# Three-part network: S5 and spatial-gating block, sixteen routed experts, attention-recurrence block

A Trainium2 kernel in Tile, and a series of changes to it. Each change is traced through the code, then its result is given.

`program` runs `block1`, `moe` and `block2` in turn, and they share the DRAM tile `k.acc`. In `moe` each of sixteen experts gathers 128 token rows by index, multiplies them on TensorE with weights split into two float32r parts, scales the product by the routing probability and scatter-adds it into `k.acc`. `block2` loads `k.acc` into eight `xs` tiles, normalises and transposes them through matmuls with a diagonal, and forms its projections as seven block products per pair of weight columns. The pool `base` stays open throughout, while `PM` closes before `block2` opens `PQ` and `PS`. Tile orders reads and writes of each tile across engines, and a tag's `bufs` limits how many of its tiles are live at once.

## The inputs

The reference program's inputs, by name, type and shape:

~~~text
x: float32 [1, 1024, 1024]
norm1_g: float32 [1, 1024]
w_in: float32 [1, 1024, 3328]
b_gate: float32 [1, 2048]
gmlp_ln_g: float32 [1, 512]
gmlp_ln_b: float32 [1, 512]
gmlp_w_s: float32 [1, 8, 128, 128]
gmlp_b_s: float32 [1, 8, 128]
s5_lam_re: float32 [1, 2, 16, 64]
s5_lam_im: float32 [1, 2, 16, 64]
s5_log_dt: float32 [1, 2, 16]
s5_b_re: float32 [1, 2, 16, 64, 16]
s5_b_im: float32 [1, 2, 16, 64, 16]
s5_c_re: float32 [1, 2, 16, 16, 64]
s5_c_im: float32 [1, 2, 16, 16, 64]
s5_d: float32 [1, 16, 16]
s5_w_glu: float32 [1, 256, 256]
s5_b_glu: float32 [1, 256]
w_up_a: float32 [1, 512, 1024]
w_up_b: float32 [1, 256, 1024]
w_out: float32 [1, 1024, 1024]
norm2_g: float32 [1, 1024]
w_router: float32 [1, 1024, 16]
w_gate: float32 [1, 16, 1024, 2048]
w_up: float32 [1, 16, 1024, 2048]
w_down: float32 [1, 16, 2048, 1024]
final_g: float32 [1024]
c_2: float32 [1, 1024]
w_mod_2: float32 [1, 1024, 3072]
b_mod_2: float32 [1, 3072]
g_pre_2: float32 [1, 1024]
w_in_2: float32 [1, 1024, 9216]
conv_w_2: float32 [1, 4, 1024]
conv_b_2: float32 [1, 1024]
w_rg_2: float32 [1, 16, 64, 64]
b_rg_2: float32 [1, 1024]
w_ig_2: float32 [1, 16, 64, 64]
b_ig_2: float32 [1, 1024]
lru_lambda_2: float32 [1, 1024]
w_pa_2: float32 [1, 512, 1024]
w_pb_2: float32 [1, 1024, 1024]
w_o_2: float32 [1, 1024, 1024]
g_post_2: float32 [1, 1024]
~~~

## The kernel

This version passes the check below. Parts that the changes do not touch are left out, as marked.

~~~python
import math
import numpy as np
import concourse.bass as bass
import concourse.tile as tile
from concourse import mybir
from contextlib import ExitStack
F32 = mybir.dt.float32
FR = mybir.dt.float32r
BF = mybir.dt.bfloat16
I32 = mybir.dt.int32
AF = mybir.ActivationFunctionType
OP = mybir.AluOpType
AX = mybir.AxisListType
PSUM = bass.MemoryType.PSUM
DRAM = bass.MemoryType.DRAM
ORDER = mybir.DependencyInfo(mybir.DependencyClass.NoSync, mybir.DependencyReason.DATA)
T = 1024
D = 1024
EPS = 1e-6
SM = {}
def _lay(items):
    o = 0
    for n, w in items:
        SM[n] = (o, w)
        o += w
    return o
SMW = _lay([("ident", 128), ("anti", 128), ("ones", 128), ("g1", 8), ("bg", 16), ("bs", 8), ("bglu", 2),
            ("lre", 16), ("lim", 16), ("ldt", 16), ("dsk", 16), ("wr", 128), ("own", 16),
            ("cT", 8), ("bsh", 8), ("bsc", 8), ("gpre", 8), ("g2c", 8), ("fgc", 8)])
SQ = {}
SR = {}
def _lay2(items, at):
    o = 0
    for n, w in items:
        at[n] = (o, w)
        o += w
    return o
SRW = _lay2([("same", 128), ("later", 128), ("before", 128), ("slots", 128), ("cj", 16)], SR)
SQW = _lay2([("mprev", 128), ("mcur", 128), ("mtwo", 128),
             ("cw", 32), ("cb", 8), ("brg", 8), ("big", 8), ("lam", 8)], SQ)
S5W = 16 * 16 * 4
def prep(inp):
# ... lines 43 to 47 left out
    def pieces(w, nk, nc):
        K, N = w.shape
        return w.reshape(K // (128 * nk), nk, 128, N // nc, nc).transpose(3, 0, 2, 1, 4).reshape(N // nc, -1, 128, nk * nc)
# ... lines 51 to 53 left out
    def put(n, v):
        c, w = SM[n]
        sm[:v.shape[0], c:c + w] = v
# ... lines 57 to 77 left out
    def putr(n, v):
        c, w = SR[n]
        sr[:v.shape[0], c:c + w] = v
    sq = np.zeros((128, SQW), f)
    def putq(n, v):
        c, w = SQ[n]
        sq[:v.shape[0], c:c + w] = v
# ... lines 85 to 117 left out
    def blocks(w):
        z = np.zeros((128, 8, 128), f)
        w = w.reshape(8, 2, 64, 64)
        z[:64, :, :64] = w[:, 0].transpose(1, 0, 2)
        z[64:, :, 64:] = w[:, 1].transpose(1, 0, 2)
        return z.reshape(128, 1024)
# ... lines 124 to 138 left out
class K:
    def __init__(s, tc, ins, ctx):
        s.tc, s.nc, s.i, s.ctx = tc, tc.nc, ins, ctx
        s.pp = ctx.enter_context(tc.tile_pool(name="pp", bufs=8, space=PSUM))
        s.dp = ctx.enter_context(tc.tile_pool(name="dp", bufs=1, space=DRAM))
        s.base = ctx.enter_context(tc.tile_pool(name="base", bufs=1))
        s.pool = s.base
        s.n = 0
        s.last = {}
        s.turn = False
        s.wait = None
    def nm(s, p):
        s.n += 1
        return f"{p}{s.n}"
    def ps(s, tag="pa", bufs=4):
        if tag == "pb":
            s.turn = not s.turn
            tag = "pb" if s.turn else "pc"
        elif tag == "p2":
            tag = "pb"
        if tag != "pa":
            bufs = 2
        return s.pp.tile([128, 512], F32, name=s.nm("ps"), tag=tag, bufs=bufs)
    def t(s, shape, tag, bufs=1, dt=F32, pool=None):
        return (pool or s.pool).tile(shape, dt, name=s.nm(tag), tag=tag, bufs=bufs)
    def g(s, tag, bufs=1, dt=F32, pool=None):
        return s.t([128, 1024], tag, bufs, dt, pool)
    NR, NH = 4, 3
    def a(s, dt=FR):
        return s.t([128, 1024], "A", 16, dt, s.base)
    MW = (1152, 1152, 1152, 1040, 1040, 1040)
    def m(s, q, n=1024, dt=F32):
        return s.t([128, s.MW[q]], f"m{q}", 1, dt, s.base)[:, :n]
    def wraw(s, n=1024):
        return s.t([128, n], "wr", s.NR, pool=s.base)
    def wload(s, src, eng=None):
        raw = s.wraw()
        (eng or s.nc.sync).dma_start(raw, src)
        return raw
    def split(s, raw, hi=None, lo=None):
        if hi is None:
            hi = s.g("wh", s.NH, FR, s.base)
            lo = s.g("wl", s.NH, FR, s.base)
        s.nc.scalar.activation(hi, raw, AF.Copy)
        s.nc.vector.tensor_tensor(lo, raw, hi, op=OP.subtract)
        return hi, lo
    def mm(s, out, a, b, start=True, stop=True):
        s._pe(out, s.nc.tensor.matmul(out, a, b, start=start, stop=stop, skip_group_check=True))
    def tr(s, out, a, ident):
        s._pe(out, s.nc.tensor.transpose(out, a, ident))
    def _pe(s, out, x):
        n = out.tensor.name
        if n in s.last:
            s.tc.add_manual_dep(x.ins, s.last[n].ins.name, ORDER, reason="one group of a bank at a time")
        s.last[n] = x
        if s.wait:
            s.tc.add_manual_dep(x.ins, s.wait.ins.name, ORDER, reason="what is surely ready first")
            s.wait = None
        s.pe = x
    def mm3(s, out, ah, al, bh, bl, start, stop):
        mm = s.mm
        mm(out, ah, bh, start=start, stop=False)
        mm(out, ah, bl, start=False, stop=False)
        mm(out, al, bh, start=False, stop=stop)
    def rsqrt(s, v, n, tag, pool=None):
        nc = s.nc
        i = s.t([128, n], tag + "i", 2, I32, pool=pool)
        y = s.t([128, n], tag + "y", 2, pool=pool)
        a = s.t([128, n], tag + "a", 2, pool=pool)
        nc.vector.tensor_scalar(i, v.bitcast(I32), 1, None, op0=OP.arith_shift_right)
        nc.vector.tensor_scalar(y.bitcast(I32), i, -1.0, float(0x5F3759DF), op0=OP.mult, op1=OP.add)
        def times_v(c):
            if n == 1:
                nc.vector.scalar_tensor_tensor(a, y, v, y, op0=OP.mult, op1=OP.mult)
                return
            nc.vector.scalar_tensor_tensor(a, y, c, y, op0=OP.mult, op1=OP.mult)
            nc.vector.tensor_tensor(a, a, v, op=OP.mult)
        times_v(1.0)
        nc.vector.scalar_tensor_tensor(a, a, -10.0 / 3, a, op0=OP.add, op1=OP.mult)
        nc.vector.scalar_tensor_tensor(y, a, 5.0, y, op0=OP.add, op1=OP.mult)
        if n == 1:
            times_v(None)
            nc.vector.tensor_scalar(a, a, -27.0 / 1024, 0.5625, op0=OP.mult, op1=OP.add)
            nc.vector.tensor_tensor(y, a, y, op=OP.mult)
        else:
            times_v(-27.0 / 1024)
            nc.vector.scalar_tensor_tensor(y, a, 0.5625, y, op0=OP.add, op1=OP.mult)
        return y
    def expm1(s, x, n, tag, pool=None):
        v = s.nc.vector
        mk = lambda q, dt=F32: s.t([128, n], tag + q, 1, dt, pool)
        xc, k, r, p, e, ki = mk("x"), mk("k"), mk("r"), mk("p"), mk("e"), mk("ki", I32)
        MAG = 12582912.0
        v.tensor_scalar(xc, x, -87.0, 88.0, op0=OP.max, op1=OP.min)
        v.tensor_scalar(k, xc, 1.0 / math.log(2.0), MAG, op0=OP.mult, op1=OP.add)
        v.tensor_scalar(k, k, MAG, None, op0=OP.subtract)
        v.scalar_tensor_tensor(r, k, -0.693359375, xc, op0=OP.mult, op1=OP.add)
        v.scalar_tensor_tensor(r, k, 2.12194440054690583e-4, r, op0=OP.mult, op1=OP.add)
# ... lines 237 to 245 left out
        return e, p
def bc(ap, axis, n):
    return ap.unsqueeze(axis).to_broadcast(list(ap.shape[:axis]) + [n] + list(ap.shape[axis:]))
Q0, K0, V0, GA0, U0, GL0, MG0 = 0, 1536, 3072, 4608, 5120, 6144, 7168
SCALE = 128.0 ** -0.5
class Mod:
    def __init__(s, k):
        s.k, s.n = k, 0
        c, nc = k.c, k.nc
        s.sc = k.t([128, 8], "msc", pool=k.base)
        nc.scalar.activation(s.sc, c("cT"), AF.Sigmoid)
        nc.vector.tensor_tensor(s.sc, s.sc, c("cT"), op=OP.mult)
        k.gs, k.sh = k.t([128, 8], "mgs", pool=k.base), k.t([128, 8], "msh", pool=k.base)
        k.gpd = k.dp.tile([128, 1024], F32, name="gpd", tag="gpd")
    def step(s, tag):
        k, nc = s.k, s.k.nc
        V = nc.vector
# ... lines 263 to 296 left out
def block2(k, out, dbg=None):
    nc, i, c = k.nc, k.i, k.c
    V, S, SY, GP = nc.vector, nc.scalar, nc.sync, nc.gpsimd
    dbg = dbg or {}
    ident = c("ident")
    MUL, ADD, SUB = OP.mult, OP.add, OP.subtract
    halves = [slice(0, 512), slice(512, 1024)]
    dram = lambda n, shape=(128, 1024): k.dp.tile(list(shape), F32, name=n, tag=n)
    PQ = k.tc.tile_pool(name="PQ", bufs=1)
# ... lines 306 to 309 left out
    PS = k.tc.tile_pool(name="PS", bufs=1)
    k.pool = PS.__enter__()
    rows = lambda tt: slice(tt * 128, (tt + 1) * 128)
    def spread(n, t):
        a = i[n]
        SY.dma_start(t, bass.AP(tensor=a.tensor, offset=a.offset, ap=[[0, 128], [1, 1024]]))
    class Spill:
        def __init__(s, dst):
            s.dst = dst
        def one(s, h, p):
            st = k.t([128, 512], "st", 2)
            S.activation(st, p, AF.Copy)
            SY.dma_start(s.dst[:, halves[h]], st)
        def two(s, h, a, b):
            st = k.t([128, 512], "st", 2)
            V.tensor_tensor(st, a, b, op=ADD)
            SY.dma_start(s.dst[:, halves[h]], st)
    class Keep:
        def __init__(s, dst):
            s.dst = dst
        def one(s, h, p):
            S.activation(s.dst[:, halves[h]], p, AF.Copy)
        def two(s, h, a, b):
            V.tensor_tensor(s.dst[:, halves[h]], a, b, op=ADD)
    class Merge:
        def __init__(s, m, q):
            s.dst, s.gate = yd[m], k.m(q)
            SY.dma_start(s.gate, mgd[8 + m])
            S.activation(s.gate, s.gate, AF.Sigmoid)
        def one(s, h, p):
            st = k.t([128, 512], "st", 2)
            V.tensor_tensor(st, p, s.gate[:, halves[h]], op=MUL)
            SY.dma_start(s.dst[:, halves[h]], st)
        def two(s, h, a, b):
            st = k.t([128, 512], "st", 2)
            V.tensor_tensor(st, a, b, op=ADD)
            V.tensor_tensor(st, st, s.gate[:, halves[h]], op=MUL)
            SY.dma_start(s.dst[:, halves[h]], st)
    hgd = [dram(f"hgd{f}") for f in range(8)]
    hsd = {n: [dram(f"h{n}d{x}") for x in range(2)] for n in ("s1", "s2", "s3", "s4")}
    yd = [dram(f"yd{m}") for m in range(8)]
    gad = [dram(f"gad{j}") for j in range(4)]
# ... lines 352 to 356 left out
    def tick():
        if running and next(running[0], running) is running:
            running.pop(0)
    def ukeep(f):
        u = k.m(5 * (f % 2), 1027)
        GP.memset(u[:, :3], 0.0)
        pending.append(lru(f, u))
        return Keep(u[:, 3:])
    w = lambda c: i["w_in2"][c // 128, 0]
    two = lambda c0, mk, x: tuple((w(c0 + y * 128), lambda y=y: mk(y)) for y in (x, x + 1))
    at = lambda n, g, j: (w(col[n] + g * 512 + j * 128), lambda: Spill(qkv[n, g, j]))
    near = [(at(n, 0, j), at(n, 1, j)) for j in range(4) for n in "qkv"]
    cols = []
    for f in range(0, 8, 2):
        cols += near[f:f + 2] + [two(U0, ukeep, f), two(GL0, lambda x: Spill(sgd[x]), f)]
    cols += near[8:]
    cols += [(at(n, 2, j), at(n, 2, j + 1)) for n in "qkv" for j in (0, 2)]
    cols += [two(GA0, lambda x: Spill(gad[x]), x) for x in (0, 2)]
    cols += [two(MG0, lambda x: Spill(mgd[x]), x) for x in (8, 10, 12, 14, 0, 2, 4, 6)]
    NI = len(cols)
    cols += [tuple((i["w_pb"][m, 0], lambda m=m: Merge(m, (2 + m) % 6)) for m in (x, x + 1)) for x in (0, 2, 4, 6)]
    ops_of = dict(P1="11", P2="12", P3="s4", P4="22", P5="s1", P6="s2", P7="s3")
    ops = {n: ([k.a(), k.a()], [k.a(), k.a()]) for n in ("11", "12", "s1", "22")}
    gops = {}
    def part(n, kk, of=ops):
        sl = slice((kk % 2) * 512, (kk % 2) * 512 + 512)
        return tuple(z[kk // 2][:, sl] for z in of[n])
    TWICE = ("P2",)
    class Pair:
        def __init__(s, n):
            s.o = [mk for _, mk in cols[n]]
            s.t = None
            s.n, s.ops = n, ops if n < NI else gops
            s.raw = [k.wload(src) for src, _ in cols[n]]
        def A(s):
            s.a = k.split(s.raw[0])
        def sums(s, eng=V):
            s.t = k.t([128, 1024], "t12")
            (a0, a1), (b0, b1), (t0, t1) = ((z[:, :512], z[:, 512:]) for z in (*s.raw, s.t))
            eng.tensor_tensor(t0, b0, a0, op=SUB)
            eng.tensor_tensor(t1, b1, t0, op=SUB)
            eng.tensor_tensor(b0, b1, b0, op=SUB)
            eng.tensor_tensor(a1, a1, t1, op=SUB)
        def B(s):
            if not s.t:
                s.sums()
            s.b = k.split(s.t)
        def C(s):
            s.c = k.split(s.raw[1])
        def D(s):
            s.d = k.g("wh", k.NH, FR, k.base), k.g("wl", k.NH, FR, k.base)
            k.split(s.raw[0][:, 512:], s.d[0][:, :512], s.d[1][:, :512])
        def product(s, p, n, w, o, start):
            for kk in range(4):
                cs = slice(o + kk * 128, o + kk * 128 + 128)
                h, l = part(ops_of[n], kk, s.ops)
                k.mm3(p, w[0][:, cs], w[1][:, cs], h, l, start and kk == 0, kk == 3)
            tick()
            if s.n % 2 and n in TWICE:
                tick()
        def first(s):
            s.o = [mk() for mk in s.o]
            s.p = k.ps()
            s.product(s.p, "P1", s.a, 0, True)
            s.p1 = k.t([128, 512], "p1", 2)
            S.activation(s.p1, s.p, AF.Copy)
        def second(s):
            s.product(s.p, "P2", s.a, 512, False)
            s.o[0].one(0, s.p)
        def rest(s, after):
            new = lambda n: k.t([128, 512], n)
            p = k.ps()
            s.product(p, "P6", s.b, 512, True)
            u2 = new("u2")
            V.tensor_tensor(u2, s.p1, p, op=ADD)
            after(3)
            p = k.ps()
            s.product(p, "P5", s.b, 0, True)
            u5 = new("u5")
            V.tensor_tensor(u5, u2, p, op=ADD)
            after(0)
            q = k.ps()
            s.product(q, "P7", s.c, 0, True)
            s.o[1].two(1, u5, q)
            after(1)
            s.product(p, "P3", s.c, 512, False)
            s.o[1].two(0, u2, p)
            after(2)
            s.product(q, "P4", s.d, 0, False)
            s.o[0].two(1, u2, q)
            running.extend(pending)
            pending.clear()
    lam = cq("lam")
    z8 = lambda: k.t([128, 8], k.nm("sp"), pool=pq)
    ax, s_, s2, pz, mx = z8(), z8(), z8(), z8(), z8()
    m8, p4 = z8(), z8()
    def softplus():
        hold(V.scalar_tensor_tensor(ax, lam, -1.0, lam, op0=MUL, op1=OP.min), 3)
        z, _ = k.expm1(ax, 8, "spe", pq)
        V.tensor_scalar(s2, z, 2.0, None, op0=ADD)
        V.reciprocal(s2, s2)
        V.tensor_tensor(s_, z, s2, op=MUL)
# ... lines 459 to 467 left out
    def lru(f, u):
# ... lines 469 to 486 left out
        P = []
# ... lines 488 to 522 left out
        SY.dma_start(hgd[f], r)
    def sums():
        lo, hi = halves
        todo = None
        for x in range(5):
            if x < 4:
                g, r, t = (k.m(3 * (x % 2) + y) for y in range(3))
                SY.dma_start(g, hgd[x])
                SY.dma_start(r, hgd[x + 4])
                yield
            if todo:
                put, g_, r_, t_ = todo
                GP.tensor_tensor(t_[:, lo], g_[:, hi], r_[:, hi], op=ADD)
                put("s1", t_[:, lo])
                GP.tensor_tensor(g_[:, hi], g_[:, lo], g_[:, hi], op=SUB)
                put("s3", g_[:, hi])
                yield
                GP.tensor_tensor(t_[:, hi], t_[:, lo], g_[:, lo], op=SUB)
                put("s2", t_[:, hi])
                GP.tensor_tensor(r_[:, lo], r_[:, lo], t_[:, hi], op=SUB)
                put("s4", r_[:, lo])
                yield
            todo = (lambda n, z, x=x: SY.dma_start(hsd[n][x // 2][:, halves[x % 2]], z)), g, r, t
# ... lines 546 to 556 left out
        def __init__(s, g, j):
            s.g, s.j = g, j
        def load_v(s):
            s.vt = k.m(2)
            SY.dma_start(s.vt, qkv["v", s.g, s.j])
        def load_qk(s):
            s.q, s.kt = k.m(0), k.m(1)
            SY.dma_start(s.q, qkv["q", s.g, s.j])
            SY.dma_start(s.kt, qkv["k", s.g, s.j])
        def turn_v(s):
            s.v = k.m(3)
            for h in range(2):
                p = k.ps("pb")
                for m in range(4):
                    k.tr(p[:, m * 128:(m + 1) * 128], s.vt[:, tok(s.g, 4 * h + m)], ident)
                S.activation(s.v[:, halves[h]], p, AF.Copy)
# ... lines 573 to 592 left out
        def turn(s, u):
            ms, W = tiles[s.g][u]
            nb = len(ms) * W // 128
            p = k.ps("pb")
            for x in range(nb):
                k.tr(p[:, x * 128:(x + 1) * 128], s.sb[:, x * 128:(x + 1) * 128], ident)
            s.pt = k.t([128, 512], "pt")
            S.activation(s.pt[:, :nb * 128], p[:, :nb * 128], AF.Copy)
# ... lines 601 to 626 left out
    def attention():
        heads = [Head(g, j) for j in range(4) for g in (0, 1)] + [Head(2, j) for j in range(4)]
        units = [(n, u) for n, h in enumerate(heads) for u in range(len(tiles[h.g]))]
        heads[0].load_v()
        heads[0].load_qk()
# ... lines 632 to 650 left out
        def load(j):
            C = [k.m(3 * (j % 2) + g, 1040) for g in range(3)]
            for g in range(3):
                SY.dma_start(C[g].rearrange("p (m d) -> p m d", m=8), od[g, j].rearrange("(p m) d -> p m d", m=8))
            return C
        nxt = load(0)
        for j in range(4):
            R = nxt
            yield
            C = [z.rearrange("p (m d) -> p m d", m=8) for z in R]
# ... lines 661 to 665 left out
            for g in range(3):
                V.tensor_tensor(w[:, g], mn, C[g][:, :, 129], op=SUB)
            S.activation(w, w, AF.Exp)
            yield
# ... lines 670 to 673 left out
            V.reciprocal(mn, mn)
            V.tensor_tensor(w, w, bc(mn, 1, 3), op=MUL)
            o3 = [C[g][:, :, :128] for g in range(3)]
            for g in range(3):
                V.tensor_tensor(o3[g], o3[g], bc(w[:, g], 2, 128), op=MUL)
                yield
            V.tensor_tensor(o3[0], o3[0], o3[1], op=ADD)
            yield
            V.tensor_tensor(o3[0], o3[0], o3[2], op=ADD)
            if "o" in dbg:
                SY.dma_start(dbg["o"].rearrange("(p m) d -> p m d", m=8)[:, :, j * 128:(j + 1) * 128], o3[0])
            yield
            for h, hs in enumerate(halves):
                p = k.ps("pb")
                for m in range(4):
                    k.tr(p[:, m * 128:(m + 1) * 128], o3[0][:, 4 * h + m, :], ident)
                S.activation(R[1][:, :1024].rearrange("p (t m) -> p m t", m=8)[:, 4 * h:4 * h + 4], p.rearrange("p (m t) -> p m t", m=4), AF.Copy)
            SY.dma_start(otd[j], R[1][:, :1024])
    p0, p1 = Pair(0), Pair(1)
    p0.A()
    p1.A()
    p0.B()
    p1.sums(GP)
    fg2 = k.m(4)
    spread("fg", fg2)
    S.activation(fg2, fg2, AF.Square)
    xs = [k.g("S", 12) for _ in range(8)]
    a2 = [k.g("S", 12) for _ in range(4)]
    for tt in range(8):
        SY.dma_start(xs[tt], k.acc[rows(tt), :])
    F = [k.m(q) for q in range(4)]
    rn = []
    def split(n, kk, src):
        h, l = part(n, kk)
        S.activation(h, src, AF.Copy)
        return V.tensor_tensor(l, src, h, op=SUB)
    ready = []
    def hold(x, n):
        if n:
            k.tc.add_manual_dep(x.ins, ready[n - 1].ins.name, ORDER, reason="the norms first")
    def stats(half, t4, v):
        z = (a2 if half else F)[t4][:, :1024]
        S.activation(z, xs[4 * half + t4], AF.Square, accum_out=v[:, t4:t4 + 1])
        hold(V.scalar_tensor_tensor(z, z, 1.0, fg2, op0=MUL, op1=MUL, accum_out=v[:, 4 + t4:5 + t4]), half)
    def norms(v):
        V.tensor_scalar(v[:, :4], v[:, :4], 1.0 / D, EPS, op0=MUL, op1=ADD)
        V.tensor_scalar(v[:, 4:], v[:, 4:], 1.0 / D, None, op0=MUL)
        V.scalar_tensor_tensor(v[:, 4:], v[:, :4], EPS, v[:, 4:], op0=MUL, op1=ADD)
        rn.append(k.rsqrt(v, 8, "n1", pq))
        dg = k.t([128, 512], "st", 2).rearrange("p (m t) -> p m t", m=4)
        ready.append(V.tensor_tensor(dg, bc(ident, 1, 4), bc(rn[-1][:, 4:], 2, 128), op=MUL))
        return dg
    def turned(half, kk, dst, dg):
        p = k.ps("pb" if half or kk % 2 else "pa")
        for t4 in range(4):
            k.mm(p[:, t4 * 128:(t4 + 1) * 128], xs[4 * half + t4][:, kk * 128:(kk + 1) * 128], dg[:, t4, :])
        S.activation(dst, p, AF.Identity, scale=k.gs[:, kk:kk + 1], bias=k.sh[:, kk:kk + 1])
    va, vb = (k.t([128, 8], "sq1", 2) for _ in range(2))
    for t4 in range(4):
        stats(0, t4, va)
    dg = norms(va)
    a11 = [F[kk][:, :512] for kk in range(4)]
    a12 = [F[kk][:, 512:1024] for kk in range(4)]
    for kk in range(8):
        dst = (a11 + a12)[kk]
        turned(0, kk, dst, dg)
        split(("11", "12")[kk // 4], kk % 4, dst)
        if kk % 2:
            stats(1, kk // 2, vb)
    dg = norms(vb)
    p0.first()
    def room(n):
        z = [k.g("S", 12, FR) for _ in range(4)]
        ops[n] = z[:2], z[2:]
    room("s2")
    a21 = [z[:, :512] for z in a2]
    a22 = [z[:, 512:] for z in a2]
    s1 = [k.m(4 + kk // 2)[:, :1024] if kk % 2 == 0 else None for kk in range(4)]
    s1 = [s1[kk // 2 * 2][:, (kk % 2) * 512:(kk % 2) * 512 + 512] for kk in range(4)]
    for kk in range(4):
        turned(1, kk, a21[kk], dg)
        turned(1, kk + 4, a22[kk], dg)
        V.tensor_tensor(s1[kk], a21[kk], a22[kk], op=ADD)
        V.tensor_tensor(a21[kk], a11[kk], a21[kk], op=SUB)
        V.tensor_tensor(a11[kk], s1[kk], a11[kk], op=SUB)
        split("s2", kk, a11[kk])
        GP.tensor_tensor(a12[kk], a12[kk], a11[kk], op=SUB)
    p1.first()
    p0.second()
    p1.second()
    early = k.pe
    room("s3")
    p0.C()
    p0.D()
    for n, z in (("s1", s1), ("s3", a21), ("22", a22)):
        for kk in range(4):
            split(n, kk, z[kk])
    room("s4")
    for kk in range(4):
        x = split("s4", kk, a12[kk])
    ready.append(x)
    NP = len(cols)
    raws, places = {}, [0]
    O = []
    def gload(n):
        raws[n] = []
        for x in range(2):
            z = k.m(places[0] % 6)
            places[0] += 1
            raws[n].append(z)
            if n in hsd:
                SY.dma_start(z, hsd[n][x])
                continue
            for y, hs in enumerate(halves):
                SY.dma_start(z[:, hs], hgd[(4 if n[1] == "2" else 0) + 2 * x + y][:, halves[n[0] == "2"]])
    def gput(n, then=None):
        z = [k.g("S", 12, FR) if n in ("s2", "s3", "s4") else k.a() for _ in range(4)]
        gops[n] = z[:2], z[2:]
        for x in range(2):
            k.split(raws[n][x], z[x], z[2 + x])
        if then:
            gload(then)
    def gated(js):
        for j in js:
            o, g = k.m((4 + j) % 6), k.wraw()
            SY.dma_start(o, otd[j])
            SY.dma_start(g, gad[j])
            S.activation(g, g, AF.Silu)
            V.tensor_tensor(o, o, g, op=MUL)
            O.append(o)
    def osplit(js):
        for j in js:
            O[j] = k.split(O[j], k.a(), k.a())
    late = {(NI - 1, 3): lambda: gput("11", "s1"), (NI - 1, 0): lambda: gput("s2", "s3"), (NI - 1, 1): lambda: gput("12", "s4"),
            (NI - 1, 2): lambda: gput("s1", "22"), (NI - 1, 4): lambda: gput("s3"), (NI, 3): lambda: gput("s4"), (NI, 0): lambda: gput("22"),
            (NP - 2, 0): lambda: gated((0, 1)), (NP - 1, 0): lambda: osplit((0, 1)), (NP - 1, 1): lambda: gated((2, 3)),
            (NP - 1, 2): lambda: osplit((2, 3))}
    pair = [p0, p1]
    for n in range(NP):
        if n > 1:
            if n == NI - 1:
                while running:
                    tick()
                for z in ("11", "s2", "12"):
                    gload(z)
            pair[n].first()
        elif n == 1:
            p1.D()
            softplus()
        if n == 16:
            running.extend((sums(), attention()))
        if n + 1 < NP and n:
            pair.append(Pair(n + 1))
        def after(x):
            if x == 3:
                if n > 1:
                    pair[n].second()
                    pair[n].D()
            elif n + 1 < NP:
                if n or x:
                    (pair[n + 1].A, pair[n + 1].B, pair[n + 1].C)[x]()
            late.get((n, x), lambda: None)()
# ... lines 836 to 842 left out
    PF = k.tc.tile_pool(name="PF", bufs=1)
    k.pool = PF.__enter__()
    B = lambda dt=FR: k.g("B", 16, dt)
# ... lines 846 to 903 left out
def block1(k, dbg=None):
    nc, i = k.nc, k.i
    V, S, PE, SY, GP = nc.vector, nc.scalar, nc.tensor, nc.sync, nc.gpsimd
# ... lines 907 to 913 left out
    PB = k.tc.tile_pool(name="PB", bufs=1)
    k.pb = PB.__enter__()
    P1 = k.tc.tile_pool(name="P1", bufs=1)
# ... lines 917 to 939 left out
    vs = [k.g("U", 4, pool=k.pb) for _ in range(4)]
    def project(c0, hc, pc=None, pair=False):
        pc = pc or [k.split(k.wload(w_in[c0 // 256 + hc, q])) for q in range(2)]
        for tt in range(8):
            if not pair or tt % 2 == 0:
                p = k.ps()
            o = p[:, tt % 2 * 256:tt % 2 * 256 + 256] if pair else p[:, :256]
            for kk in range(8):
                wh, wl = pc[kk // 4]
                cs = slice((kk % 4) * 256, (kk % 4) * 256 + 256)
                sl = slice(tt * 128, tt * 128 + 128)
                k.mm3(o, xh[kk][:, sl], xl[kk][:, sl], wh[:, cs], wl[:, cs], kk == 0, kk == 7)
            yield o, tt, vs[tt // 2][:, (tt % 2) * 512 + hc * 256:(tt % 2) * 512 + hc * 256 + 256]
# ... lines 953 to 980 left out
    def put_v(o, tt, d):
        S.activation(d, o, AF.Gelu, scale=r_t[:, tt:tt + 1])
    def put_u(o, tt, d):
        t = k.t([128, 512], "gt", 2)[:, :256]
        S.activation(t, o, AF.Gelu, scale=r_t[:, tt:tt + 1])
        V.tensor_tensor(d, d, t, op=OP.mult)
    gd = [k.dp.tile([128, 1024], F32, name=f"gd{m}", tag=f"gd{m}") for m in range(16)]
    def gate(m):
        wh, wl = k.split(k.wload(i["w_ing"][m, 0]))
        for nh in range(2):
            p = k.ps()
            gt = k.t([128, 512], "gt", 2)
            ns = slice(nh * 512, nh * 512 + 512)
            for kk in range(8):
                cs = slice(kk * 128, kk * 128 + 128)
                k.mm3(p, wh[:, cs], wl[:, cs], xh[kk][:, ns], xl[kk][:, ns], kk == 0, kk == 7)
            V.tensor_tensor(gt, p, r_bc[:, ns], op=OP.mult)
            S.activation(gt, gt, AF.Sigmoid, bias=c("bg")[:, m:m + 1])
            SY.dma_start(gd[m][:, ns], gt)
    def layernorm(n):
        v = vs[n // 2][:, (n % 2) * 512:(n % 2) * 512 + 512]
        st = k.t([128, 6], "bst", 2)
        ag = k.t([128, 2], "bag", 2)
        V.bn_stats(st, v)
        V.bn_aggr(ag, st)
        ve = k.t([128, 1], "bve", 2)
        V.tensor_scalar(ve, ag[:, 1:2], EPS, None, op0=OP.add)
        rs = k.rsqrt(ve, 1, "bn")
        V.tensor_scalar(v, v, ag[:, 0:1], rs, op0=OP.subtract, op1=OP.mult)
        V.tensor_tensor(v, v, ln[:, :512], op=OP.mult)
        V.tensor_tensor(v, v, ln[:, 512:], op=OP.add)
    def spatial(g):
        p = k.ps()
        vg = lambda q: vs[q].rearrange("p (n c) -> p n c", n=2)[:, :, g * 64:(g + 1) * 64]
        for q in range(4):
            k.mm(p[:, q * 128:(q + 1) * 128], wsT[:, g * 128:(g + 1) * 128], vg(q), start=True, stop=True)
        for q in range(4):
            S.activation(vg(q), p[:, q * 128:(q + 1) * 128].rearrange("p (n c) -> p n c", n=2), AF.Identity, bias=c("bs")[:, g:g + 1])
# ... lines 1019 to 1061 left out
    P2 = k.tc.tile_pool(name="P2", bufs=1)
# ... lines 1063 to 1128 left out
    P3 = k.tc.tile_pool(name="P3", bufs=1)
# ... lines 1130 to 1133 left out
    for j in range(8):
# ... lines 1135 to 1146 left out
        rt.tile(j, xj)
# ... lines 1148 to 1150 left out
class Router:
    def __init__(s, k):
        s.k = k
        nc, c = k.nc, k.c
        k.acc = k.dp.tile([T, D], F32, name="acc", tag="acc")
        k.h2 = k.dp.tile([T, D + 16], F32, name="h2", tag="h2")
# ... lines 1157 to 1165 left out
    def tile(s, j, x1):
        k, nc, c = s.k, s.k.nc, s.k.c
        V, S = nc.vector, nc.scalar
# ... lines 1169 to 1192 left out
        P = s.P[:, j, :]
# ... lines 1194 to 1201 left out
        k.tc.add_manual_dep(y.ins, x.ins.name, ORDER, reason="the probabilities first")
        V.tensor_copy(h2[:, 1024:], P)
        nc.sync.dma_start(s.h2v[:, j, :], h2)
    def row(s, q, n):
        return s.rows[:n, q * 128:(q + 1) * 128]
# ... lines 1207 to 1219 left out
    def turned(s, b, c0, n):
        k = s.k
        m = b.shape[0]
        p = k.ps("pc")
        k.tr(p[:, :m], b, k.c("ident")[:m, :m])
        t = k.t([128, 64], "rv", 2, pool=k.base)[:, :m]
        k.nc.scalar.activation(t, p[:, :m], AF.Copy)
        p = k.ps("pc")
        k.mm(p[:n, :128], t[:, c0:c0 + n], k.c("anti"))
        return p[:n, :128]
    def merge(s, a, b, c0, q):
        V = s.k.nc.vector
# ... lines 1232 to 1256 left out
    def finish(s):
        k, nc, c = s.k, s.k.nc, s.k.c
        V, S = nc.vector, nc.scalar
# ... lines 1260 to 1300 left out
def s5(k, raw, ss):
    nc, c = k.nc, k.c
    V, S, PE, SY = nc.vector, nc.scalar, nc.tensor, nc.sync
    ident, anti = c("ident"), c("anti")
    n_ = [0]
    def t16(n=16):
        n_[0] += 1
        return k.t([128, n], f"s5_{n_[0]}")
    tt = lambda o, a, b, op: V.tensor_tensor(o, a, b, op=op)
    MUL, ADD, SUB = OP.mult, OP.add, OP.subtract
# ... lines 1311 to 1318 left out
    MAG = 12582912.0
# ... lines 1320 to 1344 left out
    def cdiv(o, a, b, x, y, op):
        tt(o, a, x, MUL)
        tt(t1, b, y, MUL)
        tt(o, o, t1, op)
        tt(o, o, n2, MUL)
    cdiv(wr, mr, li, c("lre"), c("lim"), ADD)
    cdiv(wi, li, mr, c("lre"), c("lim"), SUB)
    def square(a, b):
        x, y, z = t16(), t16(), k.t([128, 16], "s5z", 2)
        tt(x, a, a, MUL)
        tt(z, b, b, MUL)
        tt(x, x, z, SUB)
        V.scalar_tensor_tensor(y, a, 2.0, b, op0=MUL, op1=MUL)
        return x, y
    L = {1: (lr, li)}
    U = {1: (cs, sn)}
# ... lines 1361 to 1366 left out
    B = raw[:, :512].rearrange("p (r d h) -> p r d h", r=2, h=16)
    C = raw[:, 512:].rearrange("p (r d h) -> p r d h", r=2, h=16)
    bt = k.m(5, 768).rearrange("p (q n) -> p q n", q=3)
    t_, t2_, t3_ = (bt[:, q].rearrange("p (d h) -> p d h", h=16) for q in range(3))
    W = lambda a: bc(a, 2, 16)
# ... lines 1372 to 1393 left out
    for qd in range(4):
        yield
        p0 = 2 * qd
        def col(a):
            return a.rearrange("p (e q) -> p e q", e=2)[:, :, p0:p0 + 2]
        tB = k.m(3)
        tm = k.m(4)
        BL = [tB[:, r * 512:(r + 1) * 512].rearrange("p (e q n h) -> p e q n h", e=2, q=2, n=8) for r in range(2)]
# ... lines 1402 to 1409 left out
        def power(dst, at, to, m, cnt, e, o):
            w = lambda a: bc(bc(col(a)[:, e], 2, cnt), 3, 16)
            n = 32 * cnt
            tv = [tm[:, o + r * n:o + (r + 1) * n].rearrange("p (q n h) -> p q n h", q=2, n=cnt) for r in range(2)]
            return ([d[:, e, :, to:to + cnt] for d in dst], [d[:, e, :, at:at + cnt] for d in dst], [w(a) for a in L[m]], tv)
# ... lines 1415 to 1418 left out
        CB = [k.m(r, 1152).rearrange("p (e q g n) -> p e q g n", e=2, q=2, g=2) for r in range(2)]
# ... lines 1420 to 1424 left out
        ET = []
        for r in range(2):
# ... lines 1427 to 1430 left out
            E = k.t([128, 516], f"s5E{r}")[:, :512]
# ... lines 1432 to 1435 left out
        M = k.g("s5M")
        Mv = M.rearrange("p (e g n) -> p e g n", e=2, g=4)
        for e in range(2):
            KK = k.m(5)[:16, :960].rearrange("p (g n) -> p g n", g=4)
# ... lines 1440 to 1471 left out
        X = []
# ... lines 1473 to 1482 left out
        Z = k.m(3)
        W_ = k.m(2, 1152)
# ... lines 1485 to 1508 left out
        for e in range(2):
            p = k.ps("pb", 4)
            for q in range(2):
                for r in range(2):
                    k.mm(p[:, q * 256:(q + 1) * 256], St[r][:, 2 * e + q, 0:128], CB[r][:, e, q, :, 16:], start=(r == 0), stop=False)
                for gl in range(2):
                    g = 2 * q + gl
                    k.mm(p[:, g * 128:(g + 1) * 128], Uq[:, e * 512 + g * 128:e * 512 + g * 128 + 128], Mv[:, e, g, :], start=False, stop=(gl == 1))
            ov = oq[:, e * 512:(e + 1) * 512].rearrange("p (j g h) -> p g j h", j=8, g=4)
            S.activation(ov, p.rearrange("p (g j h) -> p g j h", g=4, j=8), AF.Copy)
        if qd % 2 == 0:
            yt = k.g("yT", 2, pool=k.pb)
            yT.append(yt)
        rows = slice((qd % 2) * 64, (qd % 2) * 64 + 64)
        yv = yt.rearrange("p (c j) -> p j c", j=8)
        for jh in range(2):
            p = k.ps("pb", 4)
            for j in range(4 * jh, 4 * jh + 4):
                o = p[rows, (j % 4) * 128:(j % 4) * 128 + 128]
                k.mm(o, oq[:, j * 64:j * 64 + 64], ident, start=True, stop=False)
                k.mm(o, oq[:, 512 + (7 - j) * 64:512 + (7 - j) * 64 + 64], anti, start=False, stop=True)
            S.activation(yv[rows, 4 * jh:4 * jh + 4, :], p[rows, :].rearrange("p (j c) -> p j c", j=4), AF.Gelu)
    yield
def moe(k, dbg=None):
    nc, i, c = k.nc, k.i, k.c
    V, S, SY, GP = nc.vector, nc.scalar, nc.sync, nc.gpsimd
    dbg = dbg or {}
    ident = c("ident")
    PM = k.tc.tile_pool(name="PM", bufs=1)
    k.pool = PM.__enter__()
    NE, NF = 16, 2048
    cnt = [0]
    turns = ["A"] * 16 + ["wr"] * 4 + ["mr"] * 4
    first = ["A"] * 16 + ["th", "tl"] + ["wr"] * 4 + ["mr"] * 4 + [5, 4]
    MH = 3
    def piece(src):
        n = cnt[0]
        cnt[0] += 1
        q = first[n] if n < len(first) else turns[(n - len(first)) % len(turns)]
        raw = (k.a(F32) if q == "A" else k.wraw() if q == "wr" else k.g("mr", 4) if q == "mr"
               else k.m(q) if q in range(6) else k.g(q))
        if len(first) + 3 <= n < len(first) + 6:
            x = GP.dma_start(raw, src)
            k.tc.add_manual_dep(x.ins, k.rows.ins.name, ORDER, reason="the rows first")
        else:
            SY.dma_start(raw, src)
        h, l = (k.g("wh", k.NH, FR, k.base), k.g("wl", k.NH, FR, k.base)) if n % 2 == 0 else (k.g("mh", MH, FR), k.g("ml", MH, FR))
        a = S.activation(h, raw, AF.Copy)
        if n < 6:
            k.tc.add_manual_dep(a.ins, k.route.ins.name, ORDER, reason="routing first")
        (GP if n < 6 else V).tensor_tensor(l, raw, h, op=OP.subtract)
        return h, l
    def gather(e):
        oh = k.t([128, 8, 128], "oh", 1, BF)
        sl = k.slotT.rearrange("p (j e) -> p j e", j=8)[:, :, e]
        x = V.tensor_tensor(oh, bc(k.slots, 1, 8), bc(sl, 2, 128), op=OP.is_equal)
        if e == 1:
            k.tc.add_manual_dep(x.ins, k.first.ins.name, ORDER, reason="the first expert first")
        p = k.ps("pb")
        cj = k.cj.rearrange("p (j t) -> p j t", t=2)
        for j in range(8):
            k.mm(p[:, :2], oh[:, j, :], cj[:, j, :], j == 0, j == 7)
        a = k.t([128, 1], "ixa", 2)
        ix = k.t([128, 1], "ix", 3, I32)
        S.activation(a, p[:, 0:1], AF.Copy, scale=8.0)
        x = V.tensor_tensor(ix, a, p[:, 1:2], op=OP.add)
        if e == 0:
            k.first = x
        xs = k.m(e % 2, 1040)
        x = GP.indirect_dma_start(out=xs, out_offset=None, in_=k.h2[:, :],
                                  in_offset=bass.IndirectOffsetOnAxis(ap=ix[:, :1], axis=0))
        if e == 0:
            k.rows = x
        return ix, xs
    def transposed(src, tag, bufs):
        h, l = k.g(tag + "h", bufs, FR), k.g(tag + "l", bufs, FR)
        for q in range(2):
            p = k.ps("pb")
            for m in range(4):
                k.tr(p[:, m * 128:(m + 1) * 128], src[:, (4 * q + m) * 128:(4 * q + m) * 128 + 128], ident)
            hs = slice(q * 512, q * 512 + 512)
            S.activation(h[:, hs], p, AF.Copy)
            V.tensor_tensor(l[:, hs], p, h[:, hs], op=OP.subtract)
        return h, l
    def product(w, x, first, last, ps):
        for kk in range(8):
            wh, wl = piece(w(kk))
            xs = slice(kk * 128, kk * 128 + 128)
            for h in range(2):
                hs = slice(h * 512, h * 512 + 512)
                k.mm3(ps[h], x[0][:, xs], x[1][:, xs], wh[:, hs], wl[:, hs], first and kk == 0, last and kk == 7)
    X, hid, G, Dn = {}, {}, {}, {}
    units = [(e, h) for e in range(NE) for h in range(2)]
    def fetch(e):
        X[e] = gather(e)
    def turn(e):
        X[e] += (transposed(X[e][1], "x", 2),)
    def gate(u):
        e, h = units[u]
        G[u] = [k.ps("pa") for _ in range(2)]
        product(lambda kk: i["w_gate"][e, h, kk], X[e][2], True, True, G[u])
    def up(u):
        e, h = units[u]
        g = k.m(2 + u % 2)
        for q in range(2):
            S.activation(g[:, q * 512:(q + 1) * 512], G[u][q], AF.Silu)
        P = [k.ps("pa") for _ in range(2)]
        product(lambda kk: i["w_up"][e, h, kk], X[e][2], True, True, P)
        for q in range(2):
            V.tensor_tensor(g[:, q * 512:(q + 1) * 512], g[:, q * 512:(q + 1) * 512], P[q], op=OP.mult)
        hid[u] = g
    def down(u, tag="t"):
        e, h = units[u]
        x = transposed(hid[u], tag, 1 if tag == "t" else 2)
        if h == 0:
            Dn[e] = [k.ps("pb") for _ in range(2)]
        product(lambda kk: i["w_down"][e, h * 1024 + kk * 128:h * 1024 + kk * 128 + 128, :], x, h == 0, h == 1, Dn[e])
        if h == 1:
            ix, xs, _ = X[e]
            y = k.m(4 + e % 2)
            for q in range(2):
                S.activation(y[:, q * 512:(q + 1) * 512], Dn[e][q], AF.Copy, scale=xs[:, 1024 + e:1025 + e])
            GP.indirect_dma_start(out=k.acc[:, :], out_offset=bass.IndirectOffsetOnAxis(ap=ix[:, :1], axis=0),
                                  in_=y, in_offset=None, compute_op=OP.add)
    fetch(0)
    turn(0)
    gate(0)
    n = len(units)
    for u in range(n - 1):
        e, h = units[u]
        if h == 0 and e + 1 < NE:
            fetch(e + 1)
        up(u)
        if h == 1 and e + 1 < NE:
            turn(e + 1)
        gate(u + 1)
# ... lines 1645 to 1649 left out
    PM.__exit__(None, None, None)
def program(tc, ins, out):
    with ExitStack() as ctx:
        k = K(tc, ins, ctx)
        block1(k)
        moe(k)
        block2(k, out)
def kernel(**inputs):
    import concourse.bacc as _bacc
    from concourse.bass_utils import run_bass_kernel_spmd as _run
    nc = _bacc.Bacc("TRN2", target_bir_lowering=False, num_devices=1)
    arrays, ins = {}, {}
    for name, a in prep(inputs).items():
        arrays[f"in_{name}_dram"] = a
        ins[name] = nc.dram_tensor(f"in_{name}_dram", a.shape, mybir.dt.from_np(a.dtype), kind="ExternalInput").ap()
    out = nc.dram_tensor("out_0_dram", (1024, 1024), F32, kind="ExternalOutput").ap()
    with tile.TileContext(nc) as tc:
        program(tc, ins, out)
    r = _run(nc, [arrays], core_ids=[0])
    return r.results[0]["out_0_dram"].reshape(1, T, D)
~~~

## The check

Each version is built for the chip and then run in the instruction-level simulator with its race detector on. The run must end, and the outputs must be finite and agree with the reference within bounds. A version can fail by a data race (a PSUM bank conflict among them), a semaphore race, a deadlock, NaN or inf, wrong values, a read of memory that it has not written, or a refusal by the build. The simulator fills memory that was never written with NaN and refuses most reads of bytes that still belong to an earlier tile. Tile gives a tile its slot at its first write; tiles of one tag take their slots in the order in which the code first writes them, while other ready work may be reordered; a deadlock over slots is found when the kernel is built.

## Change 1, to the kernel above

~~~diff
--- before.py
+++ after.py
@@ -376,7 +376,7 @@
     NI = len(cols)
     cols += [tuple((i["w_pb"][m, 0], lambda m=m: Merge(m, (2 + m) % 6)) for m in (x, x + 1)) for x in (0, 2, 4, 6)]
     ops_of = dict(P1="11", P2="12", P3="s4", P4="22", P5="s1", P6="s2", P7="s3")
-    ops = {n: ([k.a(), k.a()], [k.a(), k.a()]) for n in ("11", "12", "s1", "22")}
+    ops = {}
     gops = {}
     def part(n, kk, of=ops):
         sl = slice((kk % 2) * 512, (kk % 2) * 512 + 512)
@@ -689,17 +689,33 @@
                     k.tr(p[:, m * 128:(m + 1) * 128], o3[0][:, 4 * h + m, :], ident)
                 S.activation(R[1][:, :1024].rearrange("p (t m) -> p m t", m=8)[:, 4 * h:4 * h + 4], p.rearrange("p (m t) -> p m t", m=4), AF.Copy)
             SY.dma_start(otd[j], R[1][:, :1024])
-    p0, p1 = Pair(0), Pair(1)
-    p0.A()
-    p1.A()
-    p0.B()
-    p1.sums(GP)
+    xs = [k.a(F32) for _ in range(8)]
+    def room(n):
+        z = [k.g("S", 12, FR) if n in ("s2", "s3", "s4") else k.a() for _ in range(4)]
+        ops[n] = z[:2], z[2:]
+    room("11")
+    room("12")
+    for tt in range(4):
+        SY.dma_start(xs[tt], k.acc[rows(tt), :])
+    ix, prob, Dn = k.tail
     fg2 = k.m(4)
     spread("fg", fg2)
     S.activation(fg2, fg2, AF.Square)
-    xs = [k.g("S", 12) for _ in range(8)]
+    y, yh, yl, oh = (k.g("S", 12, dt) for dt in (F32, FR, FR, FR))
+    od4 = k.t([128, 4], "od4", 1, BF)
+    V.scalar_tensor_tensor(od4, k.slots[:, :4], -128.0, k.token.to_broadcast([128, 4]), op0=MUL, op1=ADD)
+    oh = oh[:, :512].rearrange("p (m t) -> p m t", m=4)
+    V.tensor_tensor(oh, bc(k.slots, 1, 4), bc(od4, 2, 128), op=OP.is_equal)
+    for h, hs in enumerate(halves):
+        S.activation(yh[:, hs], Dn[h], AF.Copy, scale=prob)
+        V.scalar_tensor_tensor(yl[:, hs], Dn[h], prob, yh[:, hs], op0=MUL, op1=SUB)
+    for h, hs in enumerate(halves):
+        S.activation(y[:, hs], Dn[h], AF.Copy, scale=prob)
+    GP.indirect_dma_start(out=k.acc[:, :], out_offset=bass.IndirectOffsetOnAxis(ap=ix[:, :1], axis=0),
+                          in_=y, in_offset=None, compute_op=ADD)
+    p0, p1 = Pair(0), Pair(1)
     a2 = [k.g("S", 12) for _ in range(4)]
-    for tt in range(8):
+    for tt in range(4, 8):
         SY.dma_start(xs[tt], k.acc[rows(tt), :])
     F = [k.m(q) for q in range(4)]
     rn = []
@@ -730,8 +746,17 @@
         S.activation(dst, p, AF.Identity, scale=k.gs[:, kk:kk + 1], bias=k.sh[:, kk:kk + 1])
     va, vb = (k.t([128, 8], "sq1", 2) for _ in range(2))
     for t4 in range(4):
+        for h, hs in enumerate(halves):
+            p = k.ps()
+            k.mm(p, oh[:, t4, :], yh[:, hs], True, False)
+            k.mm(p, oh[:, t4, :], yl[:, hs], False, True)
+            V.tensor_tensor(xs[t4][:, hs], p, xs[t4][:, hs], op=ADD)
         stats(0, t4, va)
     dg = norms(va)
+    p0.A()
+    p1.A()
+    p0.B()
+    p1.sums(GP)
     a11 = [F[kk][:, :512] for kk in range(4)]
     a12 = [F[kk][:, 512:1024] for kk in range(4)]
     for kk in range(8):
@@ -742,9 +767,7 @@
             stats(1, kk // 2, vb)
     dg = norms(vb)
     p0.first()
-    def room(n):
-        z = [k.g("S", 12, FR) for _ in range(4)]
-        ops[n] = z[:2], z[2:]
+    room("s1")
     room("s2")
     a21 = [z[:, :512] for z in a2]
     a22 = [z[:, 512:] for z in a2]
@@ -762,6 +785,7 @@
     p0.second()
     p1.second()
     early = k.pe
+    room("22")
     room("s3")
     p0.C()
     p0.D()
@@ -1569,11 +1593,14 @@
         for j in range(8):
             k.mm(p[:, :2], oh[:, j, :], cj[:, j, :], j == 0, j == 7)
         a = k.t([128, 1], "ixa", 2)
-        ix = k.t([128, 1], "ix", 3, I32)
+        ix = k.t([128, 1], "ix", 3, I32) if e < NE - 1 else k.t([128, 1], "lix", 1, I32, k.base)
         S.activation(a, p[:, 0:1], AF.Copy, scale=8.0)
         x = V.tensor_tensor(ix, a, p[:, 1:2], op=OP.add)
         if e == 0:
             k.first = x
+        if e == NE - 1:
+            k.token = k.t([128, 1], "token", pool=k.base)
+            V.tensor_tensor(k.token, a, p[:, 1:2], op=OP.add)
         xs = k.m(e % 2, 1040)
         x = GP.indirect_dma_start(out=xs, out_offset=None, in_=k.h2[:, :],
                                   in_offset=bass.IndirectOffsetOnAxis(ap=ix[:, :1], axis=0))
@@ -1625,6 +1652,9 @@
         product(lambda kk: i["w_down"][e, h * 1024 + kk * 128:h * 1024 + kk * 128 + 128, :], x, h == 0, h == 1, Dn[e])
         if h == 1:
             ix, xs, _ = X[e]
+            if e == NE - 1:
+                k.tail = ix, xs[:, 1024 + e:1025 + e], Dn[e]
+                return
             y = k.m(4 + e % 2)
             for q in range(2):
                 S.activation(y[:, q * 512:(q + 1) * 512], Dn[e][q], AF.Copy, scale=xs[:, 1024 + e:1025 + e])
~~~

The last expert's scatter-add moves from `moe` into `block2`, where its rows also reach `xs[0]` to `xs[3]` through a one-hot matmul, and operand tiles and the first pairs' splits are allocated and issued later. Two things are to be checked: whether each of the eight `xs` tiles receives the last expert's contribution exactly once, and whether the "A" and "S" slots are released in an order that lets every `room` proceed.

The loads of `xs[0]` to `xs[3]` from `k.acc` are written above `GP.indirect_dma_start(out=k.acc[:, :]`, and those under `for tt in range(4, 8):` below it. All touch the tile `k.acc`, so the scatter-add waits for the first four, and `xs[4]` to `xs[7]` read its sum. For the others, `od4` subtracts 128 times the tile number from the token, and `oh` is 1 where a slot number 0 to 127 matches. bf16 holds those integers exactly and rounds no other integer into them, so each selected row gets `yh` plus `yl` once.

Tag "A" has 16 slots: eight `xs`, four for "11", four for "12". "s1" and "22" are first written after every `turned(1, ...)`, the last readers of `xs`, and take its eight slots. Tag "S" has 12: `y`, `yh`, `yl`, `oh`, four `a2`, four for "s2". "s3" takes the first four after the scatter-add and one-hot matmuls; "s4" takes those of `a2` after the splits of "s3" and "22". `ix`, `token` and `prob` lie in `base`, so the room of `PM` is released without waiting for the scatter-add. No reader waits for a slot that it must free itself.

Verdict: it passes the check.

Result: the version passed the check.

## Change 2, on top of change 1

~~~diff
--- before.py
+++ after.py
@@ -175,12 +175,12 @@
         raw = s.wraw()
         (eng or s.nc.sync).dma_start(raw, src)
         return raw
-    def split(s, raw, hi=None, lo=None):
+    def split(s, raw, hi=None, lo=None, eng=None):
         if hi is None:
             hi = s.g("wh", s.NH, FR, s.base)
             lo = s.g("wl", s.NH, FR, s.base)
-        s.nc.scalar.activation(hi, raw, AF.Copy)
-        s.nc.vector.tensor_tensor(lo, raw, hi, op=OP.subtract)
+        s.parts = (s.nc.scalar.activation(hi, raw, AF.Copy),
+                   (eng or s.nc.vector).tensor_tensor(lo, raw, hi, op=OP.subtract))
         return hi, lo
     def mm(s, out, a, b, start=True, stop=True):
         s._pe(out, s.nc.tensor.matmul(out, a, b, start=start, stop=stop, skip_group_check=True))
@@ -388,8 +388,8 @@
             s.t = None
             s.n, s.ops = n, ops if n < NI else gops
             s.raw = [k.wload(src) for src, _ in cols[n]]
-        def A(s):
-            s.a = k.split(s.raw[0])
+        def A(s, eng=V):
+            s.a = k.split(s.raw[0], eng=eng)
         def sums(s, eng=V):
             s.t = k.t([128, 1024], "t12")
             (a0, a1), (b0, b1), (t0, t1) = ((z[:, :512], z[:, 512:]) for z in (*s.raw, s.t))
@@ -701,6 +701,9 @@
     fg2 = k.m(4)
     spread("fg", fg2)
     S.activation(fg2, fg2, AF.Square)
+    for tt in range(4):
+        SY.dma_start(xs[tt], k.acc[rows(tt), :])
+    ix, prob, Dn = k.tail
     y, yh, yl, oh = (k.g("S", 12, dt) for dt in (F32, FR, FR, FR))
     od4 = k.t([128, 4], "od4", 1, BF)
     V.scalar_tensor_tensor(od4, k.slots[:, :4], -128.0, k.token.to_broadcast([128, 4]), op0=MUL, op1=ADD)
@@ -727,9 +730,10 @@
     def hold(x, n):
         if n:
             k.tc.add_manual_dep(x.ins, ready[n - 1].ins.name, ORDER, reason="the norms first")
-    def stats(half, t4, v):
+    def squares(half, t4, v):
         z = (a2 if half else F)[t4][:, :1024]
-        S.activation(z, xs[4 * half + t4], AF.Square, accum_out=v[:, t4:t4 + 1])
+        return z, S.activation(z, xs[4 * half + t4], AF.Square, accum_out=v[:, t4:t4 + 1])
+    def weighted(half, t4, v, z):
         hold(V.scalar_tensor_tensor(z, z, 1.0, fg2, op0=MUL, op1=MUL, accum_out=v[:, 4 + t4:5 + t4]), half)
     def norms(v):
         V.tensor_scalar(v[:, :4], v[:, :4], 1.0 / D, EPS, op0=MUL, op1=ADD)
@@ -745,17 +749,23 @@
             k.mm(p[:, t4 * 128:(t4 + 1) * 128], xs[4 * half + t4][:, kk * 128:(kk + 1) * 128], dg[:, t4, :])
         S.activation(dst, p, AF.Identity, scale=k.gs[:, kk:kk + 1], bias=k.sh[:, kk:kk + 1])
     va, vb = (k.t([128, 8], "sq1", 2) for _ in range(2))
+    zs = []
     for t4 in range(4):
         for h, hs in enumerate(halves):
             p = k.ps()
             k.mm(p, oh[:, t4, :], yh[:, hs], True, False)
             k.mm(p, oh[:, t4, :], yl[:, hs], False, True)
             V.tensor_tensor(xs[t4][:, hs], p, xs[t4][:, hs], op=ADD)
-        stats(0, t4, va)
+        z, sqd = squares(0, t4, va)
+        zs.append(z)
+    for t4 in range(4):
+        weighted(0, t4, va, zs[t4])
     dg = norms(va)
-    p0.A()
-    p1.A()
-    p0.B()
+    p0.A(GP)
+    k.tc.add_manual_dep(k.parts[0].ins, sqd.ins.name, ORDER, reason="the squares first")
+    p1.A(GP)
+    k.tc.add_manual_dep(k.parts[0].ins, sqd.ins.name, ORDER, reason="the squares first")
+    p0.sums(GP)
     p1.sums(GP)
     a11 = [F[kk][:, :512] for kk in range(4)]
     a12 = [F[kk][:, 512:1024] for kk in range(4)]
@@ -764,7 +774,9 @@
         turned(0, kk, dst, dg)
         split(("11", "12")[kk // 4], kk % 4, dst)
         if kk % 2:
-            stats(1, kk // 2, vb)
+            weighted(1, kk // 2, vb, squares(1, kk // 2, vb)[0])
+    p0.B()
+    hold(k.parts[1], 1)
     dg = norms(vb)
     p0.first()
     room("s1")
~~~

The squares and weighted sums become separate passes, the first pairs' subtractions and sums go to GpSimd, `p0.B` is issued later, and the first four `xs` loads are written a second time. Two things are to be checked: whether `p1.sums` can get the single "t12" slot with `p0.B` now written after it, and whether every load of `xs[0]` to `xs[3]` reads `k.acc` before the last scatter-add.

Tag "t12" has one slot. `p0.sums(GP)` takes it, and `p1.sums(GP)` waits until `p0.B()`, written after the `for kk in range(8):` loop, has read that tile. `p0.B` finds `s.t` set, so it only splits, on ScalarE and VectorE, into the third of three "wh" and "wl" slots after `p0.A` and `p1.A`. `hold(k.parts[1], 1)` puts its subtraction behind `ready[0]` from `norms(va)`, and `sqd` comes from the loop above; neither reads anything of `p1`. The loop between puts nothing on GpSimd. So `p0.B` runs without `p1.sums`, and the slot passes on.

Both sets of loads of `xs[0]` to `xs[3]` are written above `GP.indirect_dma_start(out=k.acc[:, :]`. That instruction writes the tile `k.acc`, so it waits for all eight reads. No write to `k.acc` lies between the sets, so the second brings the same rows. The addition `V.tensor_tensor(xs[t4][:, hs], p, xs[t4][:, hs], op=ADD)` follows both, so each row gets the last expert once.

Verdict: it passes the check.

Result: the version passed the check.

## Change 3, on top of change 1

~~~diff
--- before.py
+++ after.py
@@ -1593,7 +1593,7 @@
         for j in range(8):
             k.mm(p[:, :2], oh[:, j, :], cj[:, j, :], j == 0, j == 7)
         a = k.t([128, 1], "ixa", 2)
-        ix = k.t([128, 1], "ix", 3, I32) if e < NE - 1 else k.t([128, 1], "lix", 1, I32, k.base)
+        ix = k.t([128, 1], "ix", 3, I32)
         S.activation(a, p[:, 0:1], AF.Copy, scale=8.0)
         x = V.tensor_tensor(ix, a, p[:, 1:2], op=OP.add)
         if e == 0:
~~~

The last expert's `ix` is allocated from the "ix" tag of the pool `PM`, like the other experts', where it had its own "lix" tile in `k.base`. Two things are to be checked: whether the bytes of `ix` still hold the indices when the scatter-add in `block2` reads them after `PM.__exit__`, and whether the three "ix" slots suffice while `k.tail` keeps the last one.

The `ix` of expert 15 is now a tile of `PM`, and its last reader is `GP.indirect_dma_start(out=k.acc[:, :]` in `block2`, after `PM.__exit__(None, None, None)`. Per partition, the printed tags "A", "wr", "wh", "wl" and the six `m` tiles of `base` take about 130 KiB, those of `PM` 66 and those of `PS` 66. The Trainium skill's page "SBUF — State Buffer" gives about 208 usable, so `PS` must reuse the room of `PM`. The indices do survive, because that room is not handed on before `ix` is read.

But the scatter-add also reads `y`, an "S" tile of `PS`. `y` waits for the room of `PM`, that room for `ix`, `ix` for the scatter-add, and the scatter-add for `y`. "t12" lies in `PS` too, so `p0.B()` and `p1.sums(GP)` never run. The two raws of `p0` and the two of `p1` keep all four "wr" slots, and the first load of `Pair(2)` needs a fifth.

The three "ix" slots suffice: expert 15's tile is the last of its tag.

Verdict: it deadlocks.

Result: the version deadlocked.

~~~text
DeadlockException: Deadlock detected!
Tile wr3772_17307 (needed by I-17308, InstDMACopy from kernel.py::176) is waiting for a slot of tag 'wr' of pool 'base' (bufs=4); all of that tag's slots are held by wr3666_16792, wr3667_16794, wr3668_16796, wr3669_16798.
If the tiles on a line above must be live at the same time, raise bufs= for their tag or give some of them another tag.
  line 1696, in kernel: with tile.TileContext(nc) as tc:
~~~

## Change 4, on top of change 2

~~~diff
--- before.py
+++ after.py
@@ -695,9 +695,6 @@
         ops[n] = z[:2], z[2:]
     room("11")
     room("12")
-    for tt in range(4):
-        SY.dma_start(xs[tt], k.acc[rows(tt), :])
-    ix, prob, Dn = k.tail
     fg2 = k.m(4)
     spread("fg", fg2)
     S.activation(fg2, fg2, AF.Square)
@@ -1605,7 +1602,7 @@
         for j in range(8):
             k.mm(p[:, :2], oh[:, j, :], cj[:, j, :], j == 0, j == 7)
         a = k.t([128, 1], "ixa", 2)
-        ix = k.t([128, 1], "ix", 3, I32) if e < NE - 1 else k.t([128, 1], "lix", 1, I32, k.base)
+        ix = k.t([128, 1], "ix", 3, I32)
         S.activation(a, p[:, 0:1], AF.Copy, scale=8.0)
         x = V.tensor_tensor(ix, a, p[:, 1:2], op=OP.add)
         if e == 0:
~~~

The earlier of the two sets of `xs[0]` to `xs[3]` loads and `k.tail` unpackings is removed, and the last expert's `ix` comes from the "ix" tag of `PM` instead of `k.base`. Two things are to be checked: whether the remaining loads fill `xs[0]` to `xs[3]` from `k.acc` before the scatter-add, and whether `ix` keeps its bytes past `PM.__exit__` until that scatter-add reads them.

The loads that remain, after `S.activation(fg2, fg2, AF.Square)`, are written above `GP.indirect_dma_start(out=k.acc[:, :]`, and `ix, prob, Dn = k.tail` still precedes its first use. Nothing read the tiles between the two sets. The scatter-add waits for the four reads of `k.acc`, so `xs[0]` to `xs[3]` are filled in time.

`ix` now lies in `PM`, and the scatter-add reads it after `PM.__exit__(None, None, None)`. The printed tags take about 130 KiB per partition in `base`, 66 in `PM` and 66 in `PS`, against 208 usable, so `PS` reuses the room of `PM`. That room stays taken until `ix` has been read, so its bytes are kept. The scatter-add that reads it needs `y`, an "S" tile of `PS`, and `y` cannot be written before `PM` gives way: each waits for the other.

"t12" is a tag of `PS` as well, so `p0.sums(GP)` and `p1.sums(GP)` never start. Their four raws hold all four "wr" slots, and `Pair(2)`, made at `n == 1`, waits for one forever.

Verdict: it deadlocks.

Result: the version deadlocked.

~~~text
DeadlockException: Deadlock detected!
Tile wr3772_17307 (needed by I-17308, InstDMACopy from kernel.py::176) is waiting for a slot of tag 'wr' of pool 'base' (bufs=4); all of that tag's slots are held by wr3666_16792, wr3667_16794, wr3668_16796, wr3669_16798.
If the tiles on a line above must be live at the same time, raise bufs= for their tag or give some of them another tag.
  line 1705, in kernel: with tile.TileContext(nc) as tc:
~~~
